# Pairwise transposition of the second-norm rows before and at the start of the up projection

A Trainium2 kernel in Tile, reviewed for correctness before it was run.

## The reference

~~~python
import jax, jax.numpy as jnp
from jax import lax
import numpy as np
D_MODEL = 1024
BATCH = 1
SEQ = 256
DEPTH = 1
DEC_BATCH = 1
DEC_SEQ = 1024
PAST_LEN = 128
HEAD_DIM = 64
A_HEADS = 8
A_KV_HEADS = 2
A_WINDOW = 128
B_GROUPS = ((128, 1), (512, 4), (2048, 16))
B_HEADS_PER_GROUP = 4
B_HEADS = B_HEADS_PER_GROUP * len(B_GROUPS)
N_BIAS_HEADS = A_HEADS + B_HEADS
REL_BUCKETS = 32
REL_MAX_DISTANCE = 1024
D_FF = 4 * D_MODEL
A_Q = A_HEADS * HEAD_DIM
A_KV = A_KV_HEADS * HEAD_DIM
B_W = B_HEADS * HEAD_DIM
B_OUT = B_HEADS_PER_GROUP * HEAD_DIM
IN_COLS = A_Q + 2 * A_KV + 3 * B_W + 2 * D_MODEL
RMS_EPS = 1e-6
NEG_INF = -1e30
kernel_name = 'hybrid_gated_window_dilated_encoder'
def _rmsnorm(x, g):
    x32 = x.astype(jnp.float32)
    y = x32 * lax.rsqrt(jnp.mean(x32 * x32, axis=-1, keepdims=True) + RMS_EPS)
    return (y * g.astype(jnp.float32)).astype(x.dtype)
def _rel_bucket(rel):
    half = REL_BUCKETS // 2
    max_exact = half // 2
    n = np.abs(rel)
    large = max_exact + (np.log(np.maximum(n, 1) / max_exact)
                         / np.log(REL_MAX_DISTANCE / max_exact) * (half - max_exact)).astype(np.int32)
    large = np.minimum(large, half - 1)
    return (np.where(rel > 0, half, 0) + np.where(n < max_exact, n, large)).astype(np.int32)
def _banded_attention(q, k, v, n, dist_scale, bias_table, sink):
    b, L, H, dh = q.shape
    G = k.shape[2]
    r = H // G
    nb = -(-L // n)
    Lp = nb * n
    qb = jnp.pad(q, ((0, 0), (0, Lp - L), (0, 0), (0, 0))).reshape(b, nb, n, G, r, dh)
    kv_pad = ((0, 0), (n, Lp - L + n), (0, 0), (0, 0))
    kp = jnp.pad(k, kv_pad).reshape(b, nb + 2, n, G, dh)
    vp = jnp.pad(v, kv_pad).reshape(b, nb + 2, n, G, dh)
    kb = jnp.concatenate([kp[:, :-2], kp[:, 1:-1], kp[:, 2:]], axis=2)
    vb = jnp.concatenate([vp[:, :-2], vp[:, 1:-1], vp[:, 2:]], axis=2)
    s = jnp.einsum('bnqgrd,bnkgd->bngrqk', qb, kb).astype(jnp.float32) * (dh ** -0.5)
    rel = np.arange(3 * n)[None, :] - n - np.arange(n)[:, None]
    bias = bias_table.astype(jnp.float32)[_rel_bucket(rel * dist_scale)]
    bias = jnp.transpose(bias.reshape(n, 3 * n, G, r), (2, 3, 0, 1))
    kpos = np.arange(nb)[:, None] * n + np.arange(3 * n)[None, :] - n
    valid = (np.abs(rel) <= n)[None] & ((kpos >= 0) & (kpos < L))[:, None, :]
    logits = jnp.where(valid[None, :, None, None], s + bias, NEG_INF)
    m = jnp.max(logits, axis=-1)
    if sink is not None:
        sink_r = sink.astype(jnp.float32).reshape(G, r)[..., None]
        m = jnp.maximum(m, sink_r)
    p = jnp.exp(logits - m[..., None])
    denom = jnp.sum(p, axis=-1)
    if sink is not None:
        denom = denom + jnp.exp(sink_r - m)
    o = jnp.einsum('bngrqk,bnkgd->bnqgrd', p.astype(vb.dtype), vb).astype(jnp.float32)
    o = o / jnp.transpose(denom, (0, 1, 4, 2, 3))[..., None]
    o = o.reshape(b, Lp, H, dh)[:, :L].astype(q.dtype)
    lse = jnp.transpose(m + jnp.log(denom), (0, 1, 4, 2, 3)).reshape(b, Lp, H)[:, :L]
    return o, lse
def _to_residues(t, dil):
    b, S = t.shape[:2]
    t = jnp.moveaxis(t.reshape((b, S // dil, dil) + t.shape[2:]), 2, 1)
    return t.reshape((b * dil, S // dil) + t.shape[3:])
def _from_residues(t, dil):
    bd, L = t.shape[:2]
    t = jnp.moveaxis(t.reshape((bd // dil, dil, L) + t.shape[2:]), 1, 2)
    return t.reshape((bd // dil, L * dil) + t.shape[3:])
def _dilated_mixture(q, k, v, bias_b):
    b, S, _, dh = q.shape
    outs, lses = [], []
    for gi, (window, dil) in enumerate(B_GROUPS):
        hs = slice(gi * B_HEADS_PER_GROUP, (gi + 1) * B_HEADS_PER_GROUP)
        o, lse = _banded_attention(_to_residues(q[:, :, hs], dil), _to_residues(k[:, :, hs], dil),
                                   _to_residues(v[:, :, hs], dil), window // (2 * dil), dil,
                                   bias_b[:, hs], None)
        outs.append(_from_residues(o, dil))
        lses.append(_from_residues(lse, dil))
    alpha = jax.nn.softmax(jnp.stack(lses), axis=0)
    o = jnp.sum(alpha[..., None] * jnp.stack(outs).astype(jnp.float32), axis=0)
    return o.astype(q.dtype).reshape(b, S, B_OUT)
def _layer(x, rel_bias, g_mix, w_in, b_gate, w_branch_a, w_branch_b, w_out, sink, g_mlp, w_up, w_down):
    b, S, _ = x.shape
    h = _rmsnorm(x, g_mix)
    z = h @ w_in
    o1 = A_Q
    o2 = o1 + A_KV
    o3 = o2 + A_KV
    o4 = o3 + B_W
    o5 = o4 + B_W
    o6 = o5 + B_W
    qa = z[..., :o1].reshape(b, S, A_HEADS, HEAD_DIM)
    ka = z[..., o1:o2].reshape(b, S, A_KV_HEADS, HEAD_DIM)
    va = z[..., o2:o3].reshape(b, S, A_KV_HEADS, HEAD_DIM)
    qb = z[..., o3:o4].reshape(b, S, B_HEADS, HEAD_DIM)
    kb = z[..., o4:o5].reshape(b, S, B_HEADS, HEAD_DIM)
    vb = z[..., o5:o6].reshape(b, S, B_HEADS, HEAD_DIM)
    gates = jax.nn.sigmoid((z[..., o6:] + b_gate).astype(jnp.float32)).astype(x.dtype)
    gates = gates.reshape(b, S, 2, D_MODEL)
    o_a, _ = _banded_attention(qa, ka, va, A_WINDOW, 1, rel_bias[:, :A_HEADS], sink)
    o_b = _dilated_mixture(qb, kb, vb, rel_bias[:, A_HEADS:])
    merged = gates[:, :, 0] * (o_a.reshape(b, S, A_Q) @ w_branch_a) + gates[:, :, 1] * (o_b @ w_branch_b)
    x = x + merged @ w_out
    h = _rmsnorm(x, g_mlp)
    return x + jnp.square(jax.nn.relu(h @ w_up)) @ w_down
def _encoder(x, rel_bias, g_mix, w_in, b_gate, w_branch_a, w_branch_b, w_out, attn_sink, g_mlp, w_up, w_down, g_final):
    for l in range(DEPTH):
        x = _layer(x, rel_bias, g_mix[l], w_in[l], b_gate[l], w_branch_a[l], w_branch_b[l], w_out[l],
                   attn_sink[l], g_mlp[l], w_up[l], w_down[l])
    return _rmsnorm(x, g_final)
def setup_inputs(seed: int = 0) -> dict:
    key = jax.random.key(seed)
    ks = jax.random.split(key, 14)
    def nrm(k, shape, scale):
        return scale * jax.random.normal(k, shape, jnp.float32)
    return {
        'x_prompt': nrm(ks[0], (BATCH, SEQ, D_MODEL), 1.0),
        'x_sample': nrm(ks[1], (DEC_BATCH, DEC_SEQ, D_MODEL), 1.0),
        'rel_bias': nrm(ks[2], (REL_BUCKETS, N_BIAS_HEADS), 0.5),
        'g_mix': 1.0 + nrm(ks[3], (DEPTH, D_MODEL), 0.05),
        'w_in': nrm(ks[4], (DEPTH, D_MODEL, IN_COLS), D_MODEL ** -0.5),
        'b_gate': nrm(ks[5], (DEPTH, 2 * D_MODEL), 0.1),
        'w_branch_a': nrm(ks[6], (DEPTH, A_Q, D_MODEL), A_Q ** -0.5),
        'w_branch_b': nrm(ks[7], (DEPTH, B_OUT, D_MODEL), B_OUT ** -0.5),
        'w_out': nrm(ks[8], (DEPTH, D_MODEL, D_MODEL), D_MODEL ** -0.5),
        'attn_sink': nrm(ks[9], (DEPTH, A_HEADS), 0.5),
        'g_mlp': 1.0 + nrm(ks[10], (DEPTH, D_MODEL), 0.05),
        'w_up': nrm(ks[11], (DEPTH, D_MODEL, D_FF), D_MODEL ** -0.5),
        'w_down': nrm(ks[12], (DEPTH, D_FF, D_MODEL), D_FF ** -0.5),
        'g_final': 1.0 + nrm(ks[13], (D_MODEL,), 0.05),
    }
def reference(x_prompt, x_sample, rel_bias, g_mix, w_in, b_gate, w_branch_a, w_branch_b, w_out,
              attn_sink, g_mlp, w_up, w_down, g_final):
    y_prompt = _encoder(x_prompt, rel_bias, g_mix, w_in, b_gate, w_branch_a, w_branch_b, w_out,
                        attn_sink, g_mlp, w_up, w_down, g_final)
    y_sample = _encoder(x_sample, rel_bias, g_mix, w_in, b_gate, w_branch_a, w_branch_b, w_out,
                        attn_sink, g_mlp, w_up, w_down, g_final)
    return (y_prompt, y_sample)
_drawn_inputs = setup_inputs
def setup_inputs(seed=0):
    import zlib
    import numpy as np
    out = dict(_drawn_inputs(seed))
    spreads = {}
    factors = {'g_mix': 6.058, 'b_gate': 8.0, 'attn_sink': 8.0, 'g_mlp': 4.64}
    for name, (base, spread) in spreads.items():
        noise = np.random.default_rng([zlib.crc32(name.encode()), seed]).standard_normal(out[name].shape)
        drawn = base * np.exp(spread * noise) if base else spread * noise
        out[name] = __import__('jax').numpy.asarray(drawn.astype(out[name].dtype))
    for name, factor in factors.items():
        out[name] = (out[name] * factor).astype(out[name].dtype)
    return out
~~~

## The kernel before

This version passed the check below.

Parts that the change does not touch are left out, as marked.

~~~python
from contextlib import ExitStack
import numpy as np
import concourse.bass as bass
import concourse.tile as tile
from concourse import mybir
from concourse._compat import with_exitstack
from concourse.masks import make_identity
F32 = mybir.dt.float32
F32R = mybir.dt.float32r
AF = mybir.ActivationFunctionType
ALU = mybir.AluOpType
P = 128
D = 1024
KC = D // P
NS, NP = 1024, 256
T = NS + NP
NT = T // P
BLOCKS = ((0, 512), (512, 512), (1024, 256))
HD = 64
AH = 8
BH = 4
FF = 4 * D
EPS = 1e-6
NEG = -1e30
BUCKETS, MAXD = 32, 1024
ROW = 2 * HD + 4
OFF_Q, OFF_K, OFF_V, OFF_G = 768, 1536, 2304, 3072
N_M, N_Q, N_W, N_Z = 33, 8, 10, 3
AHEAD = 1
TH = T // 2
A11, A12, S2, S3, S1, A22, S4 = range(7)
LINES = ((1, 128, 1, 0, AH, 512, 255), (1, 64, 1, AH, BH, 384, 191), (4, 64, 1, AH + BH, BH, 384, 191),
         (2, 128, 2, AH + BH, BH, 256, 127), (8, 128, 2, AH + 2 * BH, BH, 256, 127),
         (2, 512, 8, AH + 2 * BH, BH, 256, 127))
PAIRS = [(off + 256 * g, off + 256 * g + P) for g in (2, 1, 0) for off in (OFF_K, OFF_Q)]
PAIRS += [(0, P), (2 * P, 3 * P), (512, OFF_G)] + [(OFF_G + P * c, OFF_G + P * c + P) for c in (1, 3, 5, 7, 9)]
PLAIN = range(11, 16)
HALVES = (slice(0, HD), slice(HD, P))
ALL = {mybir.EngineType.Activation, mybir.EngineType.DVE, mybir.EngineType.PE, mybir.EngineType.Pool,
       mybir.EngineType.SP}
STEPS = ((1, 1), (4, 2), (8, 2))
# ... lines 42 to 77 left out
):
    nc = tc.nc
    PSUM = bass.MemoryType.PSUM
# ... lines 81 to 90 left out
    const = ctx.enter_context(tc.tile_pool(name="const", bufs=1))
    dram = ctx.enter_context(tc.tile_pool(name="dram", bufs=1, space=bass.MemoryType.DRAM))
    small = ctx.enter_context(tc.tile_pool(name="small", bufs=4))
    slots = ctx.enter_context(tc.tile_pool(name="slots", bufs=N_M))
    psum = ctx.enter_context(tc.tile_pool(name="psum", bufs=1, space=PSUM))
    narrow, narrows = ExitStack(), []
    def slot(name, shape=(P, D), dt=F32):
        return slots.tile(list(shape), dt, name=name, tag="m", bufs=N_M)
    def wslot(name, shape=(P, D), dt=F32):
        return slots.tile(list(shape), dt, name=name, tag="w", bufs=N_W)
    def qslot(name, shape, dt=F32):
        return narrows[0].tile(list(shape), dt, name=name, tag="q", bufs=N_Q)
    def bank(tag, name=None):
        return psum.tile([P, 512], F32, name=name or tag, tag=tag, bufs={"mm": 3, "sc": 2, "pt": 2, "pv": 1}[tag])
# ... lines 105 to 140 left out
    def mm3(ps, pairs, few=4):
        seq = [x for (lh, ll), (rh, rl) in pairs for x in ((ll, rh), (lh, rl), (lh, rh))]
        for i, (a, b) in enumerate(seq):
            nc.tensor.matmul(ps, a, b, start=i == 0, stop=i == len(seq) - 1)
            if i % few == few - 1:
                yield
    def run(gen):
        for _ in gen:
            pass
# ... lines 150 to 189 left out
    ident = const.tile([P, P], F32, name="ident")
    make_identity(nc, ident)
    eps = const.tile([P, 1], F32, name="eps")
    nc.vector.memset(eps, EPS)
    bg = const.tile([P, 2 * KC], F32, name="bg")
    nsink = const.tile([P, AH], F32, name="nsink")
    tab = slot("tab")[:, :P]
    nc.gpsimd.memset(tab, 0.0)
    nm_a = const.tile([P, AH, NT], F32, name="nm_a")
    l_a = const.tile([P, AH, NT], F32, name="l_a")
# ... lines 200 to 208 left out
    NH = AH + 3 * BH
    scr_b = dram.tile([T, 2, 3, ROW], F32, name="scr_b")
    scr_o = [dram.tile([P, AH * HD], F32, name=f"scr_o{t}") for t in range(NT)]
    scr_x = [dram.tile([P, D], F32, name=f"scr_x{t}") for t in range(NT)]
    scr_u = [dram.tile([P, 7, 4, TH], F32, name=f"scr_u{g}") for g in range(FF // P // 8)]
    lines = {}
    tabs = [const.tile([P, P], F32R, name=name) for name in ("tab_lo", "tab_hi")]
    def toeplitz(i, cols, first, lo):
        a = lines[i][:, :, :]
        n, length, zero = LINES[i][4:]
        return bass.AP(a.tensor, a.offset + length * lo + zero + first, [[n * length - 1, P], [length, 2], [1, cols]])
    def line(which, make):
# ... lines 221 to 232 left out
        d = dram.tile([n, length], F32, name=f"line{which}")
        nc.gpsimd.dma_start(d, ln[h0 : h0 + n, :])
        wide = dram.tile([P, n, length], F32, name=f"wide{which}")
# ... lines 236 to 252 left out
    def left(which, k):
        hi, lo = act[which][k // 2]
        return hi[:, k % 2, :], lo[:, k % 2, :]
    def turn_halves(banks, srcs):
        for k, src in enumerate(srcs):
            for ps, r in zip(banks, HALVES):
                nc.tensor.transpose(ps[:, HD * k : HD * k + HD], src[r, :], ident[r, r])
    def turned(t, tags=("pt", "pt")):
        banks = []
        for h in range(2):
# ... lines 263 to 287 left out
    def prompt(part, tag="pv", mid=None):
# ... lines 289 to 296 left out
        return ps
    def right_pair(cols, out, make=wslot, halt=False):
        eng = nc.vector if halt else nc.gpsimd
        raw = [make("raw", (P, KC, P)) for _ in range(2)]
# ... lines 301 to 318 left out
    scr_v = dram.tile([T, 512 + P + 256], F32, name="scr_v")
    scr_qa = [dram.tile([2, 2, HD, T], F32, name=f"scr_qa{c}") for c in range(4)]
    scr_ka = dram.tile([2, 2, HD, T], F32, name="scr_ka")
    scr_qb = [[dram.tile([P, T], F32, name=f"scr_qb{g}{i}") for i in range(2)] for g in range(3)]
    scr_kb = [[dram.tile([P, T], F32, name=f"scr_kb{g}{i}") for i in range(2)] for g in range(3)]
    scr_g = [dram.tile([P, T], F32, name=f"scr_g{c}") for c in range(2 * KC)]
    scr_h = [dram.tile([P, 2, 2, 512], F32, name=f"scr_h{i}") for i in range(2)]
# ... lines 326 to 393 left out
    BATCHES = batches()
    def attention_b(make):
# ... lines 396 to 423 left out
        def scores(j):
            qk = held.pop(j)
            s = make("s", (P, 2, 2, 2 * P))
            st = small.tile([P, 4, 4], F32, name="st", tag="st", bufs=4)
# ... lines 428 to 445 left out
        def maxima(st, jobs):
            m = small.tile([P, 2], F32, name="m", tag="m")
# ... lines 448 to 454 left out
        def transposes(j):
# ... lines 456 to 462 left out
            return [(ps, len(srcs)) for ps in banks]
        def turned_rows(j, banks):
            pt = make("pt", (P, 8, P))
            live[j] = pt, live[j][1]
# ... lines 467 to 544 left out
    with ExitStack() as pre:
        late = pre.enter_context(tc.tile_pool(name="values", bufs=1))
        def own(name, shape, dt=F32, n=1):
            return late.tile(list(shape), dt, name=name, tag=name, bufs=n)
# ... lines 549 to 555 left out
        NV = (512, 384)
# ... lines 557 to 575 left out
        def square(t):
            xn[t] = slot("xn")
            ss = small.tile([P, 1], F32, name="ss")
            nc.scalar.activation(xn[t], xs[t], AF.Square, accum_out=ss)
            sds[t] = small.tile([P, 1], F32, name="sd")
            nc.scalar.activation(sds[t], ss, AF.Sqrt, bias=eps, scale=1.0 / D)
        def scale(t):
            rs = small.tile([P, 1], F32, name="rs")
# ... lines 584 to 626 left out
        raw = {}
        def values(t, v, ps, ks=range(KC), terms=range(3)):
            n = NV[v]
            for k in ks:
# ... lines 631 to 663 left out
        warm = small.tile([P, 1], F32, name="sd")
# ... lines 665 to 675 left out
        def scale_first(t):
            rs = small.tile([P, 1], F32, name="rs")
# ... lines 678 to 759 left out
    if True:
        both = first_part.enter_context(tc.tile_pool(name="both", bufs=1))
        ticks, stores = [0], []
        def stage(name, shape=(P, 512), dt=F32, n=1):
            n = {"c": 2, "z": N_Z}.get(name, n)
            return both.tile(list(shape), dt, name=name, tag=name, bufs=n)
# ... lines 766 to 824 left out
        def prompt_sum(to, ps):
            c = stage("c")
            nc.scalar.activation(c[:, :NP], ps[:, NP:], AF.Copy, scale=to.scale)
            to.sum(NS, NP, ps[:, :NP], c[:, :NP])
        def pair(b, parts, cols, nxt, hooks, beside):
            one, two = (out_of(c) for c in cols)
            x, y = bank("mm", "x"), bank("mm", "y")
# ... lines 832 to 877 left out
        def tick():
            ticks[0] += 1
            flush()
            if ticks[0] == 18 * 2 + 1 or ticks[0] > 18 * 2 + 5:
                next(att_b, None)
        b, p = iter(()), parts0
        att_b = attention_b(stage)
        for j in range(len(PAIRS)):
            if j == len(PAIRS) - 1:
                hooks = entering()
            else:
                hooks = line((4, 5, 2, 3, 1, 0)[j], stage) if j < len(LINES) else iter(())
            b, p = pair(b, p, PAIRS[j], PAIRS[j + 1] if j + 1 < len(PAIRS) else None, hooks, tick)
        run(att_b)
        flush(True)
        fetch()
# ... lines 894 to 898 left out
    narrows.append(narrow.enter_context(tc.tile_pool(name="narrows", bufs=N_Q)))
    merged = {}
    if True:
        att_pool = ExitStack()
        att = att_pool.enter_context(tc.tile_pool(name="att", bufs=3))
        def a3(name, shape=(P, 2, 3 * P), n=3, dt=F32):
            return att.tile(list(shape), dt, name=name, tag=name, bufs=n)
# ... lines 906 to 911 left out
        def scores(u, t):
# ... lines 913 to 915 left out
            m = small.tile([P, 2], F32, name="m", tag="m")
            nm = nm_a[:, 2 * u : 2 * u + 2, t]
            for h in range(2):
                ps = bank("sc")
                q = st["q"][h][:, P * t : P * t + P]
                nc.tensor.matmul(ps[:, :W], q, st["k"][1][:, P * lo : P * lo + W], start=True, stop=False)
# ... lines 922 to 935 left out
        def transposes(u, t, tag):
            W = tiles[t][1]
            s = live[u, t]
            live[u, t] = a3("pt", (P, 6, P), 2)
            srcs = [s[:, h, P * b : P * b + P] for b in range(W // P) for h in range(2)]
            banks = [bank(tag) for _ in HALVES]
            turn_halves(banks, srcs)
            return live[u, t], banks, len(srcs)
        def turned_rows(pt, banks, n):
            for ps, r in zip(banks, HALVES):
                nc.scalar.activation(pt[:, :n, r], ps[:, : HD * n].rearrange("p (i q) -> p i q", q=HD), AF.Copy)
        def values_of(*steps):
            pv = bank("pv")
            for x, (u, t) in enumerate(steps):
                lo, W, _ = tiles[t]
                pt = live.pop((u, t))
                v, rest = units[u][0]["v"]
                for h in range(2):
                    c = P * x + HD * h
                    for b in range(W // P):
                        k = lo + b
                        src = v[:, k, HALVES[u // 2]] if k < 8 else rest[:, k - 8, HALVES[u // 2]]
                        for r in HALVES:
                            nc.tensor.matmul(pv[r, c : c + HD], pt[:, 2 * b + h, r], src,
                                             start=b == 0, stop=b == W // P - 1)
            o = qslot("o", (P, 2, P))
            nc.scalar.activation(o, pv[:, : 2 * P].rearrange("p (x c) -> p x c", c=P), AF.Copy)
            for x, (u, t) in enumerate(steps):
                nc.gpsimd.dma_start(scr_o[t][:, P * u : P * u + P], o[:, x, :])
# ... lines 965 to 970 left out
        def logits():
            first, last = PLAIN[0], PLAIN[-1]
            seq = [(first, 0), (first, 2), (first + 1, 0), (first + 1, 2), (first, 1), (first + 1, 1)]
            seq += [(c, b) for c in PLAIN[2:] for b in (0, 2, 1)]
            ws, coming = {}, iter(())
            for c, b in seq:
                if c not in ws:
                    ws[c] = weight(0)
                    coming = prepare_steps()
                    next(coming)
                (hi, lo), (t0, n) = ws[c], BLOCKS[b]
                ps = bank("mm")
                yield from mm3(ps[:, :n], [((hi[:, k, :], lo[:, k, :]), h_at(k, t0, n)) for k in range(KC)],
                               2048 // n)
                z = wslot("gs", (P, 512))
                copy(z[:, :n], ps[:, :n])
                nc.gpsimd.dma_start(scr_g[c][:, t0 : t0 + n], z[:, :n])
                if (c, b) not in ((first + 1, 0), (first + 1, 2)):
                    next(coming, None)
        def load_rows(i, t):
# ... lines 991 to 994 left out
        def alpha_steps(i, t):
            r = rows_b[i, t]
            nm, ls = r[:, :, :, 2 * HD : 2 * HD + 2], r[:, :, :, 2 * HD + 2 :]
            mm = small.tile([P, 2, 2], F32, name="mm_", tag="m")
            nc.vector.tensor_tensor(mm, nm[:, :, 0], nm[:, :, 1], op=ALU.min)
            nc.vector.tensor_tensor(mm, mm, nm[:, :, 2], op=ALU.min)
            e = alphas[i, t] = small.tile([P, 2, 3, 2], F32, name="e", tag="e", bufs=2)
# ... lines 1002 to 1004 left out
            z = small.tile([P, 2, 3, 2], F32, name="z", tag="z", bufs=2)
# ... lines 1006 to 1011 left out
        def merge(i, t):
            r, e = rows_b.pop((i, t)), alphas.pop((i, t))
            for j in range(2):
                o = r[:, j, :, : 2 * HD].rearrange("p g (h d) -> p g h d", h=2)
                nc.vector.tensor_tensor(o, o, e[:, j].unsqueeze(3).to_broadcast([P, 3, 2, HD]), op=ALU.mult)
                yield
            if t // 4 not in merged:
                merged[t // 4] = slot("merged", (P, 4, 2 * P))
            m = merged[t // 4][:, t % 4 : t % 4 + 2, P * i : P * i + P]
            nc.vector.tensor_tensor(m, r[:, :, 0, : 2 * HD], r[:, :, 1, : 2 * HD], op=ALU.add)
            nc.vector.tensor_tensor(m, m, r[:, :, 2, : 2 * HD], op=ALU.add)
            yield
        def merges_of(seq):
# ... lines 1025 to 1035 left out
            for n, x in enumerate(seq):
                now = merge(*x)
                next(now)
                coming = alpha_steps(*seq[n + 1]) if n + 1 < len(seq) else iter(())
                next(coming, None)
                yield
# ... lines 1042 to 1049 left out
        rows_b = {}
    mT = Wide("mT", KC, F32, ())
    if True:
        ob_hi, ob_lo = Wide("obhi", 2, F32R, ()), Wide("oblo", 2, F32R, ())
        o_hi, o_lo = Wide("ohi", 4, F32R, ()), Wide("olo", 4, F32R, ())
        banks_t = {}
        def turn_merged(t, tag="sc"):
            if t in (0, 4, 8):
                ob_hi.block(t // 4)
                ob_lo.block(t // 4)
            ps = bank(tag)
            for j in range(2):
                nc.tensor.transpose(ps[:, P * j : P * j + P], merged[t // 4][:, t % 4, P * j : P * j + P], ident)
            parts = [(ob_hi.at(j, P * t, P), ob_lo.at(j, P * t, P), ps[:, P * j : P * j + P]) for j in range(2)]
            banks_t["b", t] = parts
            for hi, _, src in parts:
                nc.scalar.activation(hi, src, AF.Copy)
        def low_b(t):
            for hi, lo, src in banks_t.pop(("b", t)):
                nc.vector.tensor_tensor(lo, src, hi.bitcast(F32), op=ALU.subtract)
        rows_o = {}
        def load_o(t):
            rows_o[t] = slot("o", (P, AH, HD))
            nc.sync.dma_start(rows_o[t], scr_o[t].rearrange("p (h d) -> p h d", h=AH))
        def divide(t):
            o = rows_o[t]
            nc.vector.tensor_tensor(o, o, l_a[:, :, t].unsqueeze(2).to_broadcast([P, AH, HD]), op=ALU.mult)
        def turn_a(t):
            if t in (0, 4, 8):
                o_hi.block(t // 4)
                o_lo.block(t // 4)
            o = rows_o.pop(t)
            ps = bank("pt")
            for k in range(4):
                nc.tensor.transpose(ps[:, P * k : P * k + P],
# ... lines 1085 to 1090 left out
            for hi, _, src in parts:
                nc.scalar.activation(hi, src, AF.Copy)
        def low_a(t):
            for hi, lo, src in banks_t.pop(("a", t)):
# ... lines 1095 to 1108 left out
        ctx.enter_context(tc.manual_schedule(engines=ALL))
        for name, shape, n in (("bias", (P, 2, 3 * P), 2), ("pt", (P, 6, P), 2), ("s", (P, 2, 3 * P), 4)):
            a3(name, shape, n)
        steps_of(fill, 16)
        for i in range(0, len(order) + 4, 2):
            for j in range(2):
# ... lines 1115 to 1130 left out
                if j and 0 < i < len(order) + 2:
                    pieces = [transposes(*order[i - 2], "pt"), transposes(*order[i - 1], "sc")][::-1]
                    turned_rows(*pieces[0])
                if j:
# ... lines 1135 to 1141 left out
            if i == 38:
                load_o(0)
                load_o(1)
        run(merges)
        sums_a()
        w_bs = [weight(0), weight(0)]
        w_as = [None] * 4
        jobs = [(x, b, c) for b in range(3) for x in "ba" for c in range(KC if x == "b" else 4)]
        jobs += [("a", b, c) for b in range(3) for c in range(4, KC)]
        sgs = {}
        def load_gate(i):
            if i < len(jobs):
# ... lines 1154 to 1158 left out
                sgs[i, 0] = z if c % 2 == 0 else None
                nc.sync.dma_start(sgs[i], scr_g[c + KC * (x == "b")][:, t0 : t0 + n])
        def open_gate(i):
            if i < len(jobs):
                c = jobs[i][2] + KC * (jobs[i][0] == "b")
                nc.scalar.activation(sgs[i], sgs[i], AF.Sigmoid, bias=bg[:, c : c + 1])
        m_parts = {}
        def part(t, hh):
            if t >= NT:
                return
            n = 2 if hh else KC
            mhi = [qslot("mhi", (P, n, P), F32R) if hh else slot("mhi", (P, n, P), F32R) for _ in range(KC // n)]
            mlo = slot("mlo", (P, KC, P), F32R)
            for c in range(0, KC, 2):
                split(mhi[c // n][:, c % n : c % n + 2, :], mlo[:, c : c + 2, :], mT.at(c, P * t, P, 2))
            m_parts[t] = [(mhi[k // n][:, k % n, :], mlo[:, k, :]) for k in range(KC)]
        load_gate(0)
        load_gate(1)
# ... lines 1177 to 1180 left out
        for i in range(4):
# ... lines 1182 to 1184 left out
            steps_of(fill, 2)
        run(fill)
        load_gate(4)
        load_gate(5)
# ... lines 1189 to 1196 left out
        for i, (x, b, c) in enumerate(jobs):
            t0, n = BLOCKS[b]
            load_gate(i + 6)
            if i in (41, 43):
                part(i // 43, 0)
            if i in (0, 1, 2, 3, 8, 9):
                load_o(i + 4 if i < 4 else i)
            for f, t in side.get(i, ()):
                f(t)
            open_gate(i + 3)
            if i in (1, 4, 22, 31):
                fetch()
            elif i in (5, 8, 33, 35):
                w_as[(5, 8, 33, 35).index(i)] = weight(0)
            elif i in (38, 40, 42, 44):
                prepare()
            hi, lo = w_bs[c // 4] if x == "b" else w_as[c // 2]
            per, src = (4, (ob_hi, ob_lo)) if x == "b" else (2, (o_hi, o_lo))
            cols = slice(P * (c % per), P * (c % per) + P)
            ps = bank("mm")
            run(mm3(ps[:, :n], [((hi[:, k, cols], lo[:, k, cols]), tuple(y.at(k, t0, n) for y in src))
                                for k in range(2 if x == "b" else 4)]))
            if (b, 0) not in mT.t:
                mT.block(b)
            m, sg = mT.at(c, t0, n), sgs.pop(i)
            if x == "b":
                nc.vector.tensor_tensor(m, ps[:, :n], sg, op=ALU.mult)
            else:
                nc.vector.tensor_tensor(sg, ps[:, :n], sg, op=ALU.mult)
                nc.vector.tensor_tensor(m, m, sg, op=ALU.add)
    att_pool.close()
    x2 = [slot(f"x2_{t}") for t in range(NT)]
    for t in range(NT):
        nc.sync.dma_start(x2[t], x_rows(t))
    hp_raw = {}
    raws_h = {}
    def turn_prompt(t, tags=("pt", "pt")):
        if not hp_raw:
            for i in range(2):
                hp_raw[i] = slot("praw", (P, 4, NP))
        cols = slice(P * (t - 8), P * (t - 7))
        banks = turned(t, tags)
        yield
        for h in range(2):
            nc.scalar.activation(hp_raw[h][:, :, cols], banks[h], AF.Copy)
    def split_prompt():
        for i in range(4):
            hp[i] = slot("ph", (P, 2, 2, NP), F32R)
            split(hp[i][:, 0], hp[i][:, 1], hp_raw[i // 2][:, i % 2 * 2 : i % 2 * 2 + 2, :])
        hp_raw.clear()
    def turn_sample(t):
        half, cols = t // 4, slice(P * (t % 4), P * (t % 4) + P)
        if t % 4 == 0:
            for k in range(2):
                raws_h[half, k] = [slot("hraw", (P, 2, 512)) for _ in range(2)]
        banks = turned(t)
        yield
        for h in range(2):
            for i in range(2):
                nc.scalar.activation(raws_h[half, h][i][:, :, cols], banks[h][:, 2 * i : 2 * i + 2, :], AF.Copy)
    def combine():
        a11, a12, a21, a22 = raws_h[0, 0], raws_h[0, 1], raws_h[1, 0], raws_h[1, 1]
        s1 = [slot("s1", (P, 2, 512)) for _ in range(2)]
        s2 = [slot("s2", (P, 2, 512)) for _ in range(2)]
        combined.update({S1: s1, S2: s2, S3: a21, A22: a22, S4: a12})
        for q in (slice(0, 3 * P), slice(3 * P, 4 * P)):
            for i in range(2):
                nc.vector.tensor_tensor(s1[i][:, :, q], a21[i][:, :, q], a22[i][:, :, q], op=ALU.add)
                yield
                nc.vector.tensor_tensor(s2[i][:, :, q], s1[i][:, :, q], a11[i][:, :, q], op=ALU.subtract)
                yield
            for i in range(2):
                nc.vector.tensor_tensor(a21[i][:, :, q], a11[i][:, :, q], a21[i][:, :, q], op=ALU.subtract)
                yield
    combined = {}
    def combine_last(i):
        s2, a12 = combined[S2], combined[S4]
        nc.vector.tensor_tensor(a12[i], a12[i], s2[i], op=ALU.subtract)
    def second_pair(out):
        raw = [wslot("raw", (P, KC, P)) for _ in range(2)]
        for i in range(2):
            nc.sync.dma_start(raw[i], w_up3[:, :, P * (2 + i) : P * (3 + i)])
        yield
        def parts(src):
            out.append((wslot("whi", src.shape, F32R), wslot("wlo", src.shape, F32R)))
            return split_steps(*out[-1], src)
        yield from parts(raw[0])
        b11, b21, b12, b22 = raw[0][:, :4], raw[0][:, 4:], raw[1][:, :4], raw[1][:, 4:]
        ta, tb = wslot("ta", (P, 2, 4, P)), wslot("tb", (P, 2, 4, P))
        nc.vector.tensor_tensor(tb[:, 0], b12, b11, op=ALU.subtract)
        nc.vector.tensor_tensor(ta[:, 1], b22, b12, op=ALU.subtract)
        nc.vector.tensor_tensor(ta[:, 0], b22, tb[:, 0], op=ALU.subtract)
        yield
        yield from parts(ta)
        nc.vector.tensor_tensor(tb[:, 1], b21, ta[:, 0], op=ALU.subtract)
        yield from parts(tb)
        yield from parts(raw[1])
    def right_up(j, out, make=wslot):
        return right_pair([w_up3[:, :, c : c + P] for c in (2 * P * j, 2 * P * j + P)], out, make)
    with ExitStack() as pre:
        late = pre.enter_context(tc.tile_pool(name="late", bufs=4))
        def lslot(name, shape=(P, D), dt=F32):
            return late.tile(list(shape), dt, name=name, tag="l4", bufs=6)
        for i in (4, 5, 6):
            specs[n_out + i] = specs[n_out + i][:2] + (lslot,)
        gm = slot("gm2")
        nc.sync.dma_start(gm, g_mlp[0].partition_broadcast(P))
        xn = {}
        p0 = []
        b0 = right_up(0, p0, slot)
        def ahead():
            yield from b0
            yield from halves(A11, raws_h[0, 0])
            yield from halves(A12, raws_h[0, 1])
        more, sums = ahead(), combine()
        for hh in range(2):
            sl = slice(512 * hh, 512 * hh + 512)
            ws = [weight(0) for _ in range(4)]
            for t in range(NT):
                m = m_parts.pop(t)
                ps = bank("mm")
                run(mm3(ps, [(m[k], (ws[k // 2][0][:, k % 2, :], ws[k // 2][1][:, k % 2, :]))
                             for k in range(KC)]))
                if hh == 0:
                    nc.vector.tensor_tensor(x2[t][:, sl], x2[t][:, sl], ps, op=ALU.add)
                    part(t + 2, hh)
                    if 2 <= t < 6:
                        prepare()
                    if 0 < t < 5:
                        fetch()
                    if t > 7:
                        part(t - 8, 1)
                    elif t in (6, 7):
                        next(more)
                    continue
                turning = (turn_sample if t < 9 else turn_prompt)(t - 1) if t else iter(())
                next(turning, None)
                nc.vector.tensor_tensor(x2[t][:, sl], x2[t][:, sl], ps, op=ALU.add)
                xn[t] = slot("xn", (P, D))
                ss = small.tile([P, 1], F32, name="ss")
                nc.scalar.activation(xn[t], x2[t], AF.Square, accum_out=ss)
                sd = small.tile([P, 1], F32, name="sd")
                nc.scalar.activation(sd, ss, AF.Sqrt, bias=eps, scale=1.0 / D)
                if 0 < t < 7:
                    next(more)
                steps_of(sums, (0, 1, 4)[max(t - 7, 0)])
                rs = small.tile([P, 1], F32, name="rs")
                nc.vector.reciprocal(rs, sd)
                nc.vector.scalar_tensor_tensor(xn[t], x2[t], rs, gm, op0=ALU.mult, op1=ALU.mult)
                nc.sync.dma_start(scr_x[t], x2[t])
                next(turning, None)
                part(t + 2, hh)
                steps_of(more, (1, 1, 1, 1, 1, 3, 2, 0, 0, 0)[t])
                steps_of(sums, (2, 3)[t - 7] if 6 < t < 9 else 0)
        run(sums)
        run(halves(S2, combined[S2]))
    narrow.close()
    NG = FF // P // 8
    ORDER = (S1, A11, S2, S3, S4, A22, A12)
    C11, C12, C21, C22 = range(4)
    TO = ((C22, C12), (C11,), (C12,), (C21, C22), (C12,), (C21,), (C11,))
    JOBS = [(n, 2 * p + i) for p in range(NG // 2) for n in range(7) for i in range(2)]
    class Down:
        def __init__(self):
            self.blocks, self.sums, self.raw, self.rights, self.lefts = {}, {}, {}, {}, {}
            self.t, self.tags, self.late, self.banks, self.rs = {}, 0, None, {}, {}
        def make(self, name, shape=(P, 2, 512), dt=F32):
            return self.late.tile(list(shape), dt, name=name, tag="l4", bufs=8)
        def block(self, g, k, h, make=wslot, queue=None):
# ... lines 1366 to 1369 left out
        def loads(self, n, g):
            if n == 1:
                self.block(g, 1, 1, slot)
            elif n == 4:
                self.block(g, 1, 0, slot)
            elif n == 5 and g < NG - 2:
                self.block(g + 2, 0, 0)
                self.block(g + 2, 0, 1)
        def combine(self, n, g, eng=None):
            at = lambda k, h: self.blocks[g, k, h]
            if n == 0:
                self.t[g] = [slot("t1", (P, 2, 512)) for _ in range(2)]
                jobs = self.t[g], at(0, 1), at(0, 0)
            elif n == 2:
                jobs = self.t[g], at(1, 1), self.t[g]
            elif n == 3:
                jobs = at(0, 1), at(1, 1), at(0, 1)
            elif n == 5:
                jobs = self.t[g], at(1, 0), self.t[g]
            else:
                return
            for o, a, b in zip(*jobs):
                (eng or nc.gpsimd).tensor_tensor(o, a, b, op=ALU.subtract)
        def source(self, n, g):
# ... lines 1394 to 1425 left out
        def total(self, c, t):
            key, sub = ((c, t // 2), t % 2) if t < 4 else ((None, c // 2), c % 2)
            if key not in self.sums:
                self.sums[key] = slot("v", (P, 2, 512))
            return self.sums[key][:, sub, :]
# ... lines 1431 to 1454 left out
        def ahead(self, s):
# ... lines 1456 to 1469 left out
            for k in range(3):
                if one:
                    self.left(*one, k)
                yield
        def bank(self, n, t, first):
            if first and n not in (2, 3):
                tag = ("mm", "pt", "sc", "mm", "pt", "sc", "mm", "pv")[self.tags % 8]
                self.tags += 1
                self.banks[t] = bank(tag, "dn")
            return self.banks[t]
        def square(self, c, t):
            junk, row = wslot("junk", (P, 512)), self.row(c, t)
# ... lines 1482 to 1485 left out
        def spread(self, c, t):
# ... lines 1487 to 1489 left out
            self.rs[row] = small.tile([P, 1], F32, name="sd")
            nc.scalar.activation(self.rs[row], sq[:, 0:1], AF.Sqrt, bias=eps, scale=1.0 / D)
        def scale_steps(self, c, t):
            row = self.row(c, t)
            rs = small.tile([P, 1], F32, name="rs")
            nc.vector.reciprocal(rs, self.rs[row])
            a, b = self.total(c, t), self.total(c + 1, t)
            nc.scalar.activation(b, b, AF.Copy, scale=rs)
            (nc.scalar if t == 4 else nc.sync).dma_start(y_rows(row)[:, 512:], b)
            yield
# ... lines 1500 to 1502 left out
        def go(self):
            with tc.tile_pool(name="down", bufs=1) as self.late:
                for s, (n, g) in enumerate(JOBS):
                    if s == len(JOBS) - 14:
                        self.gf = wslot("gf")
                        nc.sync.dma_start(self.gf, g_final.partition_broadcast(P))
                        self.sq = small.tile([P, NT, 2], F32, name="sqs", tag="sqs", bufs=1)
                    final = TO[n][0] if n > 4 and g == NG - 1 else None
                    side = self.ahead(s)
                    for t in range(5):
                        ps = self.bank(n, t, g % 2 == 0)
                        six(ps, self.rights[n, g], [self.at(n, g, t, k) for k in range(4)],
                            g % 2 == 0 and n not in (2, 3), g % 2 == 1 and n not in (1, 2), late=t == 0)
                        next(side, None)
                        if g % 2 == 0:
                            continue
                        scaling = iter(())
                        if final is not None and t:
                            self.spread(final, t - 1)
                            scaling = self.scale_steps(final, t - 1)
# ... lines 1523 to 1526 left out
                        if g == NG - 1 and n in (3, 4):
                            self.square((C22, C12)[n - 3], t)
                        elif final is not None:
                            self.square(final, t)
                        steps_of(scaling, 1)
                    if final is not None:
                        self.spread(final, 4)
                        run(self.scale_steps(final, 4))
    with ExitStack() as pre:
        late = pre.enter_context(tc.tile_pool(name="stage", bufs=1))
        def stage(name, n, bufs=1):
            return late.tile([P, n], F32, name=name, tag=name, bufs=bufs)
# ... lines 1539 to 1545 left out
        def first_two(j, parts):
            x, y = bank("mm", "x"), bank("pt", "y")
            seven(x, A11, parts[0], 0, last=False)
            c1 = stage("c7", 512)
            nc.scalar.activation(c1, x, AF.Copy)
            seven(y, A12, parts[0], 1)
            opened[j] = x, y, c1
        def up(j, b, parts, hooks):
            def prompt_out(ps, dst):
                c = stage("cp", NP, 2)
                nc.scalar.activation(c, ps[:, NP:], AF.Copy)
                nc.vector.tensor_tensor(c, ps[:, :NP], c, op=ALU.add)
                for i, d in enumerate(dst):
# ... lines 1559 to 1562 left out
            if j == 1:
                x, y, c1 = opened.pop(j)
                z = bank("sc", "z")
            else:
                x, y, z = bank("mm", "x"), bank("pt" if j else "sc", "y"), bank("sc", "z")
                seven(x, A11, parts[0], 0, last=False)
                c1 = stage("c1", 512)
                nc.scalar.activation(c1, x, AF.Copy)
                steps_of(b, 2)
                next(hooks, None)
# ... lines 1573 to 1584 left out
            c2 = stage("c2", 512)
            nc.scalar.activation(c2, x, AF.Copy)
            if j == 1:
                relu2_sum(u11[:, :512], y, c1)
# ... lines 1589 to 1593 left out
            c7 = stage("c7", 512)
            nc.scalar.activation(c7, z, AF.Copy)
            next(hooks, None)
            seven(x, S1, parts[2], 0, False, False)
            if not j:
                steps_of(nb, 2)
            relu2_sum(u22[:, :512], x, c7)
            next(hooks, None)
            if j and nb:
                steps_of(nb, 3)
            seven(z, A22, parts[2], 1, False)
            if j:
                relu2_sum(u21[:, :512], z, c2)
            next(hooks, None)
            if not j:
                first_two(1, np_)
                next(hooks, None)
                relu2_sum(u11[:, :512], y, c1)
                relu2_sum(u21[:, :512], z, c2)
            seven(x, S4, parts[3], 1, False)
            relu2(u12[:, :512], x)
            next(hooks, None)
            if not j:
                steps_of(nb, 1)
                prompt_out(prompt(parts[0]), (u11, u21))
                steps_of(nb, 2)
            prompt_out(prompt(parts[3], "pv" if j else "mm"), (u12, u22))
            if not j:
                steps_of(nb, 1)
            join = nc.gpsimd if j else nc.vector
            join.tensor_tensor(u[S1], u21, u22, op=ALU.add)
            join.tensor_tensor(u[S2], u[S1], u11, op=ALU.subtract)
            join.tensor_tensor(u[S3], u11, u21, op=ALU.subtract)
            join.tensor_tensor(u[S4], u12, u[S2], op=ALU.subtract)
            for i in (A11, S1, A22, S2, S3, A12, S4):
                nc.sync.dma_start(scr_u[j // 4][:, i, j % 4, :], u[i])
            next(hooks, None)
            return nb, np_
        def entering():
            run(halves(S3, combined[S3]))
            yield
            run(turn_prompt(9))
            combine_last(0)
            yield
            run(halves(S1, combined[S1]))
            yield
            run(halves(A22, combined[A22]))
            yield
            yield
            combine_last(1)
            run(halves(S4, combined[S4]))
            yield
            split_prompt()
            yield
        b = b0, p0
        down = Down()
        last = FF // P // 2 - 1
        for j in range(last + 1):
            b = up(j, *b, entering() if not j else down.begin() if j == last else iter(()))
    down.go()
_INS = ["x_prompt", "x_sample", "rel_bias", "g_mix", "w_in", "b_gate", "w_branch_a", "w_branch_b", "w_out",
        "attn_sink", "g_mlp", "w_up", "w_down", "g_final"]
_OUTS = [((1, NP, D), "float32"), ((1, NS, D), "float32")]
def kernel(**inputs):
    import concourse.bacc as bacc
    from concourse.bass_utils import run_bass_kernel_spmd
    nc = bacc.Bacc("TRN2", target_bir_lowering=False, num_devices=1)
    arrays, args = {}, []
    for name, a in [(n, inputs[n]) for n in _INS] + [("hot", _constants())]:
        a = np.ascontiguousarray(a)
        arrays[f"in_{name}_dram"] = a
        args.append(nc.dram_tensor(f"in_{name}_dram", a.shape, mybir.dt.from_np(a.dtype), kind="ExternalInput").ap())
    for i, (shape, dtype) in enumerate(_OUTS):
        dt = mybir.dt.from_np(np.dtype(dtype))
        args.append(nc.dram_tensor(f"out_{i}_dram", shape, dt, kind="ExternalOutput").ap())
# ... lines 1669 to 1673 left out
~~~

## The change

The normalised rows that feed the up projection used to be transposed one token tile at a time, through `turned` and two "pt" banks. The change handles two tiles together with `turn_halves`: each tile's 64-row halves go to separate banks, one tile uses the "pt" pair and the other the "sc" pair, and each tile's evacuation is its own generator step. Sample tiles go in pairs at t = 2, 4, 6 and 8, and both prompt tiles are turned in `entering()`. The column split in `combine` moves from 3+1 tiles to 2+2 to match the pairs.

~~~diff
--- before.py
+++ after.py
@@ -1229,38 +1229,42 @@
     for t in range(NT):
         nc.sync.dma_start(x2[t], x_rows(t))
     hp_raw = {}
     raws_h = {}
-    def turn_prompt(t, tags=("pt", "pt")):
-        if not hp_raw:
+    def turn_two(t):
+        if t == 8:
             for i in range(2):
                 hp_raw[i] = slot("praw", (P, 4, NP))
-        cols = slice(P * (t - 8), P * (t - 7))
-        banks = turned(t, tags)
+        elif t % 4 == 0:
+            for k in range(2):
+                raws_h[t // 4, k] = [slot("hraw", (P, 2, 512)) for _ in range(2)]
+        banks = [[bank(tag, "tr") for _ in HALVES] for tag in ("pt", "sc")]
+        for x in range(2):
+            turn_halves(banks[x], [xn[t + x][:, P * k : P * k + P] for k in range(KC)])
+            del xn[t + x]
         yield
-        for h in range(2):
-            nc.scalar.activation(hp_raw[h][:, :, cols], banks[h], AF.Copy)
+        for x in range(2):
+            for ps, r in zip(banks[x], HALVES):
+                src = ps.rearrange("p (k q) -> p k q", k=KC)
+                c = P * ((t + x) % 4) + r.start
+                for k in range(0, KC, 4 if t == 8 else 2):
+                    if t == 8:
+                        out = hp_raw[k // 4][:, :, c : c + HD]
+                    else:
+                        out = raws_h[t // 4, k // 4][k % 4 // 2][:, :, c : c + HD]
+                    nc.scalar.activation(out, src[:, k : k + out.shape[1], :], AF.Copy)
+            yield
     def split_prompt():
         for i in range(4):
             hp[i] = slot("ph", (P, 2, 2, NP), F32R)
             split(hp[i][:, 0], hp[i][:, 1], hp_raw[i // 2][:, i % 2 * 2 : i % 2 * 2 + 2, :])
         hp_raw.clear()
-    def turn_sample(t):
-        half, cols = t // 4, slice(P * (t % 4), P * (t % 4) + P)
-        if t % 4 == 0:
-            for k in range(2):
-                raws_h[half, k] = [slot("hraw", (P, 2, 512)) for _ in range(2)]
-        banks = turned(t)
-        yield
-        for h in range(2):
-            for i in range(2):
-                nc.scalar.activation(raws_h[half, h][i][:, :, cols], banks[h][:, 2 * i : 2 * i + 2, :], AF.Copy)
     def combine():
         a11, a12, a21, a22 = raws_h[0, 0], raws_h[0, 1], raws_h[1, 0], raws_h[1, 1]
         s1 = [slot("s1", (P, 2, 512)) for _ in range(2)]
         s2 = [slot("s2", (P, 2, 512)) for _ in range(2)]
         combined.update({S1: s1, S2: s2, S3: a21, A22: a22, S4: a12})
-        for q in (slice(0, 3 * P), slice(3 * P, 4 * P)):
+        for q in (slice(0, 2 * P), slice(2 * P, 4 * P)):
             for i in range(2):
                 nc.vector.tensor_tensor(s1[i][:, :, q], a21[i][:, :, q], a22[i][:, :, q], op=ALU.add)
                 yield
                 nc.vector.tensor_tensor(s2[i][:, :, q], s1[i][:, :, q], a11[i][:, :, q], op=ALU.subtract)
@@ -1328,9 +1332,9 @@
                         part(t - 8, 1)
                     elif t in (6, 7):
                         next(more)
                     continue
-                turning = (turn_sample if t < 9 else turn_prompt)(t - 1) if t else iter(())
+                turning = turn_two(t - 2) if t in (2, 4, 6, 8) else turning if t else iter(())
                 next(turning, None)
                 nc.vector.tensor_tensor(x2[t][:, sl], x2[t][:, sl], ps, op=ALU.add)
                 xn[t] = slot("xn", (P, D))
                 ss = small.tile([P, 1], F32, name="ss")
@@ -1631,9 +1635,9 @@
             return nb, np_
         def entering():
             run(halves(S3, combined[S3]))
             yield
-            run(turn_prompt(9))
+            run(turn_two(8))
             combine_last(0)
             yield
             run(halves(S1, combined[S1]))
             yield
~~~

## The check

The check is the build for the chip, then a run in the instruction-level simulator with its race detector on. The run must end, and the outputs must be finite and agree with the reference within bounds. The ways it can end:

A. it passes
B. a data race: two accesses to the same memory (SBUF, PSUM or DRAM) that nothing orders, a PSUM bank conflict among them
C. a semaphore race: a wait that different increments can meet, or an increment or clear that is not ordered with a wait and can change what the wait sees
D. deadlock or hang: instructions wait on each other for ever, whether the build finds the cycle, the simulator stops, or the run times out
E. NaN or inf turns up in an output or on the way
F. wrong values: finite, but they differ from the reference by more than the check allows
G. a read of memory that was never written or still holds another tile's data, or an access out of bounds
H. the build refuses the kernel: no space, an operand or instruction that the hardware rules do not allow, or a check of the builder such as low-precision accumulation
I. the chip stops the program with an error

## The review, before the run

**Layout of `turn_two`.** Each bank receives eight 64-column transposes, 512 fp32 in all, so it is exactly full. The two row halves write different banks, so concurrent row tiles do not share a bank. For sample tiles, `raws_h[t // 4, k // 4][k % 4 // 2]` with k = 0, 2, 4, 6 gives the same chunk order as the old `2 * i` slices. For the prompt, c is 0, 64, 128 or 192 inside NP = 256. Shapes are [P,2,64] and [P,4,64] on both sides. Safe.

**`turning` across trips.** At t = 2 the transposes come first and tile 0 is copied at the end. Tile 1 is copied at the start of t = 3. The same pattern repeats, and tile 7 is copied at the start of t = 9.

**`combine`.** Two steps at t = 7 read tiles 4 and 5, which are already copied. Four more at t = 8 finish the first slice. The second slice starts in the middle of t = 9, after tile 7. Safe.

**"m" slots.** Two `xn` tiles now wait instead of one, but `hraw` and `praw` are first written later. By my count the live set stays within 33.

**Banks in the hh = 1 loop.** The matmul uses "mm", so "pt" and "sc" are free. Each pair is read out before the next `turn_two` writes. Safe.

**`more` against tile 3 (doubtful).** `halves(A11, raws_h[0, 0])` needs tiles 0 to 3.
- The steps of `more` number 2 in hh = 0, then reach 3, 5, 7 and 9 after t = 0 to 3, with the tenth and eleventh in t = 4.
- If `right_pair` yields like `second_pair` and `split_steps` yields twice, `b0` has 10 yields, so the eleventh step starts A11 at the end of t = 4.
- Tile 3 used to be copied just before that step. It is now copied at the start of t = 5, so the split could read unwritten columns 384..511.
- The yield count is inferred from hidden code. The fault would show only in the simulator.

**Banks in `entering()` (least trusted).** `run(turn_two(8))` takes two "pt" and two "sc" banks. All four are written before any is read out. "sc" has `bufs` 2.
- For j = 0, `up` says `bank("pt" if j else "sc", "y"), bank("sc", "z")`, so both accumulators of that trip come from "sc". The old hook asked only for "pt", which fits that choice.
- The hook is the second `next(hooks, None)` of `up(0)`. Step 1 (S3) follows A11. S1 must be ready by the hook after `c7`, A22 by the next, S4 by the hook after `first_two(1, np_)` and `split_prompt` by the hook after `relu2(u12[:, :512], x)`. That places at least one hook in the hidden lines between.
- The first hidden line after hook 1 should be `seven(y, A12, parts[0], 1)`, as in `first_two`. So y already owns a "sc" bank when hook 2 runs.
- For j = 0, y is last read by `relu2_sum(u11[:, :512], y, c1)` after `first_two(1, np_)`, which follows S1 and A22.

With one "sc" bank held by y, the first half of tile 9 gets the other. The second half has no bank until y is released. `manual_schedule(engines=ALL)` keeps PE in code order, so S3, S1 and A22 stand behind that blocked transpose. The read of y stands behind `relu2_sum(u22[:, :512], x, c7)`, which needs the S3 and S1 matmuls. The transpose waits for y's release, and that release waits for PE work behind the transpose. If z is already written, no "sc" bank is free at all. Only a hook placed before y's first write would escape this, which is unlikely right after hook 1.

Races and semaphores are generated by Tile from the access history, so they are low risk. The numerics are unchanged: the same transposes and plain fp32 copies.

The slot cycle is found at build, before the simulator could meet the A11 read.

A 0.11, B 0.01, C 0.01, D 0.69, E 0.03, F 0.02, G 0.10, H 0.02, I 0.01

Forecast: D

## The result

The version deadlocked.

~~~text
DeadlockException: Deadlock detected!
Tile tr_10231 (needed by I-10249, InstMatmult from kernel.py::259) is waiting for a slot of tag 'sc' of pool 'psum' (bufs=2); all of that tag's slots are held by tr_10230, y_10186.
If the tiles on a line above must be live at the same time, raise bufs= for their tag or give some of them another tag.
  line 1673, in kernel: with tile.TileContext(nc) as tc:
~~~

## The repair

A later version passed the same check. Against the failing version:

~~~diff
--- before.py
+++ after.py
@@ -1231,19 +1231,19 @@
     hp_raw = {}
     raws_h = {}
     def turn_two(t):
         if t == 8:
             for i in range(2):
                 hp_raw[i] = slot("praw", (P, 4, NP))
         elif t % 4 == 0:
             for k in range(2):
                 raws_h[t // 4, k] = [slot("hraw", (P, 2, 512)) for _ in range(2)]
-        banks = [[bank(tag, "tr") for _ in HALVES] for tag in ("pt", "sc")]
+        banks = [[bank(tag, "tr") for _ in HALVES] for tag in ("pt", "mm" if t == 8 else "sc")]
         for x in range(2):
             turn_halves(banks[x], [xn[t + x][:, P * k : P * k + P] for k in range(KC)])
             del xn[t + x]
         yield
         for x in range(2):
             for ps, r in zip(banks[x], HALVES):
                 src = ps.rearrange("p (k q) -> p k q", k=KC)
                 c = P * ((t + x) % 4) + r.start
                 for k in range(0, KC, 4 if t == 8 else 2):
@@ -1344,19 +1344,19 @@
                 if 0 < t < 7:
                     next(more)
                 steps_of(sums, (0, 1, 4)[max(t - 7, 0)])
                 rs = small.tile([P, 1], F32, name="rs")
                 nc.vector.reciprocal(rs, sd)
                 nc.vector.scalar_tensor_tensor(xn[t], x2[t], rs, gm, op0=ALU.mult, op1=ALU.mult)
                 nc.sync.dma_start(scr_x[t], x2[t])
                 next(turning, None)
                 part(t + 2, hh)
-                steps_of(more, (1, 1, 1, 1, 1, 3, 2, 0, 0, 0)[t])
+                steps_of(more, (1, 1, 1, 1, 0, 4, 2, 0, 0, 0)[t])
                 steps_of(sums, (2, 3)[t - 7] if 6 < t < 9 else 0)
         run(sums)
         run(halves(S2, combined[S2]))
     narrow.close()
     NG = FF // P // 8
     ORDER = (S1, A11, S2, S3, S4, A22, A12)
     C11, C12, C21, C22 = range(4)
     TO = ((C22, C12), (C11,), (C12,), (C21, C22), (C12,), (C21,), (C11,))
     JOBS = [(n, 2 * p + i) for p in range(NG // 2) for n in range(7) for i in range(2)]
~~~

## Which parts matter

Each of these was run through the same check:

- only the part of the repair at lines 1240 to 1240 (from `banks = [[bank(tag, "tr") for _ in HALVES] for tag in ("pt", "sc")]`) of the failing version: read memory that it had not written, or went out of bounds ("RuntimeError: Attempt to read data for sbuf tensor hraw_9575 (id: 1130) accessed memory that's potentially conflicting with /   - mhi_9353 (line 98, id: 1094)")
- only the part of the repair at lines 1353 to 1353 (from `steps_of(more, (1, 1, 1, 1, 1, 3, 2, 0, 0, 0)[t])`) of the failing version: deadlocked, as before

## Why

**The fault.** `turn_two` asks for four PSUM banks at once: `banks = [[bank(tag, "tr") for _ in HALVES] for tag in ("pt", "sc")]`. All its transposes are written before its first copy. The removed `run(turn_prompt(9))` turned one tile with two "pt" banks. `run(turn_two(8))` in `entering()` turns tiles 8 and 9, and tile 9 needs two "sc" banks.

"sc" has `bufs` 2. In `up`, the first trip (j = 0) takes `bank("pt" if j else "sc", "y"), bank("sc", "z")`. No other trip of `up` takes y from "sc", so the message's y_10186 belongs to that trip. The hook runs inside it. Demand on "sc" is then y plus two, against 2 slots.

**Order of events, in code order.**
1. y is first written and takes one "sc" slot.
2. The hook runs. Tile 8 goes to "pt". For tile 9, `turn_halves` alternates `for ps, r in zip(banks, HALVES)`, so the first transpose takes the last "sc" slot (tr_10230).
3. The second transpose is the first write of the other half (tr_10231). This is the waiter. Line 259 counts out to the `nc.tensor.transpose` of `turn_halves`.
4. Behind it come the other seven transposes into the first half, then the copies of both halves.
5. Much later, after `seven(x, S1, parts[2], 0, False, False)` and `first_two(1, np_)`, comes `relu2_sum(u11[:, :512], y, c1)`.

Neither holder can let go. The first copy out of tr_10230 reads four of its eight chunks, and chunks 1 to 3 are written by transposes behind the blocked one. The read of y follows `relu2_sum(u22[:, :512], x, c7)`, which needs TensorE work behind the blocked transpose. This assumes that `manual_schedule(engines=ALL)` keeps each engine in code order, and that both `relu2_sum` calls run on one engine. Their body is left out.

The holder list does not include z, so z held no slot when the transpose blocked. The line that first writes y, and the exact place of the hook, are among the lines left out.

**The repair.** `"mm" if t == 8 else "sc"` removes the deadlock. "mm" has 3 slots and the first trip's x holds one, so the two halves fit, as far as the printed lines show. They are copied out inside the same `run`, before `first_two` asks for another "mm" bank. The part runs agree: with this line alone the build ended and a different fault followed, and without it the version "deadlocked, as before". This is a cure, since the demand now fits. The trips at t = 2, 4, 6 and 8 keep "sc" in the version that passed.

**The second fault.** The schedule line has nothing to do with the deadlock. With only the bank line repaired, the run stopped on a read of hraw_9575 in memory conflicting with mhi_9353.

`turn_two(2)` starts at t = 4, copies tile 2 at the end of that trip and tile 3 at the start of t = 5. In the failing table the eleventh step of `more` falls at the end of t = 4: 2 steps in hh = 0, then 3, 5, 7 and 9 after t = 0 to 3, then two in t = 4. If that step begins `halves(A11, raws_h[0, 0])`, it reads columns 384 to 511, which tile 3 has not yet filled. The repaired table, with 0 and 4 in place of 1 and 3, keeps the total at 10 and moves the eleventh step to the middle of t = 5, after that copy. The yield count of `right_pair` is left out and the message names no trip, so this placing is inferred. It fits both runs.

## On a chip

No program reaches the chip, because the exception is raised while the kernel is built. By the code, the same waits in hardware could never be met, and the Trainium skill's "Debugging Trainium Hangs" gives an unsatisfiable set of dependencies as a cause of a hang. The masked second fault would, by the code, split stale bytes into the up projection's operand; neither was run on a chip.

## The review in hindsight

The forecast was right. The deciding step was "With one "sc" bank held by y, the first half of tile 9 gets the other", followed by placing y's last read behind `relu2_sum(u22[:, :512], x, c7)`. The message names those two holders.

One gap lies in "The second half has no bank until y is released." The message lists the first half as a holder too, and beyond "All four are written before any is read out" the review did not show why that half could not free its own slot first. The alternation in `turn_halves` shows it: when the second half blocks, only one of the first half's eight transposes has been issued.

The other branch, "If z is already written", did not occur, since z is not in the holder list.

The doubt about the eleventh step of `more` and tile 3 fits the second fault that the part run exposed, and the review correctly said that the build would stop before it.

## What to carry to other kernels

When a helper is changed to fill more PSUM banks before its first copy, add up the live tiles of each tag at every place that calls it, including hooks that run in the middle of another routine's accumulation. Check whether the tiles are written alternately, because then none is finished when a later one blocks. When evacuation moves to a later step of a loop, recount every step table that reads the result: a build deadlock can hide a read that now comes before its write.
